# A change to a kernel

A Trainium2 kernel in raw Bass. Each change is traced through the code before it is run; then its result is given, and at the end why.

## The inputs

From the reference program:

~~~python
D_MODEL = 1024
BATCH = 1
SEQ = 512
DEPTH = 2
N_MIXERS = 2
POOL_WINDOWS = (2, 4, 8, 16)
N_POOL_GROUPS = len(POOL_WINDOWS)
POOL_GROUP_DIM = D_MODEL // N_POOL_GROUPS
HEAD_DIM = 64
N_HEADS = D_MODEL // HEAD_DIM
DIL_CONFIGS = ((128, 1), (512, 4), (2048, 16))
N_DIL_GROUPS = len(DIL_CONFIGS)
ATTN_WIDTH = N_HEADS * HEAD_DIM
QKV_WIDTH = N_DIL_GROUPS * 3 * ATTN_WIDTH
D_FF = 2816
MACARON_WEIGHT = 0.5
ALPHA = (2.0 * DEPTH) ** 0.25
BETA = (8.0 * DEPTH) ** -0.25
LN_EPS = 1e-5
MASK_VALUE = -1e30
N_A = DEPTH // 2
N_B = DEPTH - N_A
N_META = 16
A_EXPAND = 128
A_HEADS = D_MODEL // A_EXPAND
A_DV = D_MODEL // A_HEADS
A_CHUNK = 64
B_HEADS = 16
B_HDIM = D_MODEL // B_HEADS
Q_BLOCK = 128
FG_BIAS_INIT = 2.0
D_FF_2 = ((8 * D_MODEL // 3 + 63) // 64) * 64
CONV_W = 3
EPS = 1e-6
_drawn_inputs = setup_inputs
def setup_inputs(seed=0):
    out = dict(first_inputs(seed))
    for name, value in second_inputs(seed + 1).items():
        if name != "x":
            out[name + "_2"] = value
    return out
def setup_inputs(seed=0):
    import zlib
    import numpy as np
    out = dict(_drawn_inputs(seed))
    spreads = {}
    factors = {}
    for name, (base, spread) in spreads.items():
        noise = np.random.default_rng([zlib.crc32(name.encode()), seed]).standard_normal(out[name].shape)
        drawn = base * np.exp(spread * noise) if base else spread * noise
        out[name] = jnp.asarray(drawn.astype(out[name].dtype))
    for name, factor in factors.items():
        out[name] = (out[name] * factor).astype(out[name].dtype)
    return out
~~~

## The kernel

This version passes the check below. Parts that the changes do not touch are left out, as marked.

~~~python
from contextlib import ExitStack
import numpy as np
import concourse.bass as bass
from concourse import mybir
F32 = mybir.dt.float32
F32R = mybir.dt.float32r
ACT = mybir.ActivationFunctionType
ALU = mybir.AluOpType
AX_X = mybir.AxisListType.X
P = 128
D = 1024
KD = D // P
S = 512
META = 16
T = S + META
# ... lines 16 to 19 left out
RING = 4
AHEAD = 2
# ... lines 22 to 26 left out
PAD = 8
# ... lines 28 to 55 left out
PARAM, N_PARAM = param_columns()
# ... lines 57 to 66 left out
def constants():
# ... lines 68 to 71 left out
    for g, w in enumerate(POOL_WINDOWS):
        count = np.minimum(t + w // 2, S) - np.maximum(t - w // 2, 0)
# ... lines 74 to 83 left out
    for odd in range(2):
        first = query // R4 < (80 if odd else 48)
# ... lines 86 to 96 left out
def plan():
    stages = []
    at = dict(
        u0=0,
        t0=0,
# ... lines 102 to 104 left out
        x0=0,
# ... lines 106 to 118 left out
    def add(kind, counts={}, **more):
        lead = stages[-1].get("lead", 0) if stages else 0
        held = [st["halved"] for st in stages if "halved" in st][-1:] or [0]
        stages.append(dict(kind=kind, led=max(0, lead - AHEAD), held=held[0], **at, **more))
        for key, n in counts.items():
            at[key + "0"] += n
# ... lines 125 to 128 left out
        add(kind, dict(u=units, t=KD, z=halved, e=halved * len(chunks), **sums, **more.pop("counts")),
            chunks=chunks, halved=halved, lead=lead, **more)
    def project(source, src0, chunks, coef, l, j, lead, early=0):
# ... lines 132 to 134 left out
    def inputs(*outs):
        return dict(i=1, s=2 * KD, y=2 * KD, x=2 * KD) if outs else {}
# ... lines 137 to 139 left out
    def ffn2(l, lead, tok_in, tok_out, after, *outs):
        add("glu2", dict(u=2 * KF, t=2 * KF, c=KF, h=KF), l=l, tok=tok_in, tok_out=tok_out)
        project2(3 * KD, K_CHUNKS, lead, tok_out, after, *outs)
    def ffn1(l, j, lead):
        add("glu", dict(u=2 * KF, t=2 * KF, g=KF, h=KF))
        project("h", 0, K_CHUNKS, 0.5, l, j, lead)
    add("load", dict(x=2 * KD), lead=4)
    ffn1(0, 0, lead=4)
# ... lines 148 to 150 left out
    ffn1(0, 2, lead=4)
# ... lines 152 to 163 stand in the diff
    ffn2(1, 0, TAIL, S, "norm13")
# ... lines 165 to 167 left out
def weight_stream(w):
# ... lines 169 to 190 left out
    def ffn1(l, which):
        ffn(w[f"ffn{which}_w_gate"][l], w[f"ffn{which}_w_up"][l], w[f"ffn{which}_w_down"][l])
# ... lines 193 to 214 left out
    def ffn2(l):
        both, down = w["ffn_w_up_2"][l], w["ffn_w_down_2"][l]
        wide = [np.zeros((D, FF), np.float32) for _ in range(2)]
        wide[0][:, :FF2], wide[1][:, :FF2] = both[:, :FF2], both[:, FF2:]
        tall = np.zeros((FF, D), np.float32)
        tall[:FF2] = down
        ffn(wide[0], wide[1], tall)
# ... lines 222 to 234 left out
def build(nc, wstream, xT, metaT, params, consts, out):
    with ExitStack() as ctx:
# ... lines 237 to 254 left out
        par = at("par", [P, N_PARAM])
# ... lines 256 to 315 left out
        g_lb = at("g_lb", [P, 4, KD])
# ... lines 317 to 342 left out
        s_hi = sem("s_hi")
        s_lo = sem("s_lo")
        s_unit = sem("s_unit")
        s_evac = sem("s_evac")
# ... lines 347 to 360 left out
        s_xlo = sem("s_xlo")
# ... lines 362 to 382 left out
        G = {name: sem("s_g_" + name) for name in (
            "tab", "neg", "lb", "f", "k", "ln", "c", "eb", "enb", "d", "ed", "qin", "kin", "kout", "turn", "kt",
            "vt", "mt", "score", "clip", "at", "ds", "state", "o", "oe", "sq", "ms", "eps", "lnr", "rs", "og")}
# ... lines 386 to 391 left out
        def psv(slot, tok=S):
            if two_banks(tok):
                return ps[:, 2 * slot:2 * slot + 2, 0:tok // 2]
            return ps[:, 2 * slot, 0:S]
        def sbv(ap, tok=S):
# ... lines 397 to 408 left out
        def beside(st, k, tile=None, split=None):
# ... lines 410 to 426 left out
        def square_buffer(st, h, k):
            c = half_cols(st["tok"], h)
            if st["kind"] == "renorm":
                return (pair[:, 0, c], pair[:, 1, c], sums[:, 0, c], sums[:, 1, c])[k % SQUARES]
# ... lines 431 to 436 stand in the diff
            return 1 if h else 6
        def par_of(name, k):
            return par[:, PARAM[name] + k:PARAM[name] + k + 1]
        def scaled_of(name, k):
            return scaled[:, PARAM[name] + k:PARAM[name] + k + 1]
# ... lines 442 to 512 left out
        def _(pe):
# ... lines 514 to 521 left out
            def unit(u, slot, tile_slot, tok, src, k0, kn, first=True, last=True, ready=None, between=None):
                pe.wait_ge(s_lo, u + 1)
                for k in range(kn):
                    if ready is not None:
                        pe.wait_ge(ready[0], ready[1] + k)
                    for a, c0, n in halves(tok):
                        m = products(2 * tile_slot + a, slot, k, src, k0 + k, c0, n,
                                     first and k == 0, last and k == kn - 1)
                    if k == kn - 1:
                        m.then_inc(s_unit, 1)
                    if between is not None:
                        between(k)
            late, between = [], []
            def first_units(st, count, tok):
# ... lines 536 to 544 stand in the diff
                    c0, n = half_of(tok, h)
                    bank, at0 = (2 * j + h, 0) if two_banks(tok) else (2 * j, h * n)
                    return pe.matmul(ps[:, bank, at0:at0 + n], w[:, (st["u0"] + j) % RING, k, :],
                                     x[:, k, c0:c0 + n], start=start, stop=stop)
                for group, k, j in ((g, k, j) for g in first for k in range(KD) for j in g):
                    if k == 0:
                        pe.wait_ge(s_lo, st["u0"] + j + 1)
                    if j == 0:
                        pe.wait_ge(s_xhi, x0 + k + 1)
                    product(0, j, k, w_hi, hi, k == 0, False)
                    product(0, j, k, w_lo, hi, False, False)
                    for f in late:
                        f(j, k)
                for k in range(KD):
                    if k == ahead:
                        for f in between:
                            f()
                        between.clear()
                    pe.wait_ge(s_xlo, x0 + k + 1)
                    for j in range(count):
                        product(0, j, k, w_hi, lo, False, k == KD - 1)
                if st["t0"]:
                    pe.wait_ge(s_evac, st["t0"])
                second = [(k, j) for k in range(both) for j in range(count)] + \
                    [(k, j) for g in groups for k in range(both, KD) for j in g]
                for k, j in second:
                    if j == 0:
                        pe.wait_ge(s_xlo, x0 + KD + k + 1)
                    product(1, j, k, w_hi, hi, k == 0, False)
                    product(1, j, k, w_lo, hi, False, False)
                    m = product(1, j, k, w_hi, lo, False, k == KD - 1)
                    if k == KD - 1:
                        m.then_inc(s_unit, 1)
                late.clear()
# ... lines 579 to 590 left out
            def begin(st, n, ks):
                src, s_in, in0 = out_source(st)
# ... lines 593 to 601 left out
            def project(st):
                chunks, tok, halved = st["chunks"], st["tok"], st["halved"]
                src, s_in, in0 = out_source(st)
# ... lines 605 to 694 left out
            def attend1(st):
# ... lines 696 to 802 left out
                nxt = follower(st)
# ... lines 804 to 813 left out
            def hgrn(st):
# ... lines 815 to 862 left out
                    m.then_inc(G["ms"], 1)
# ... lines 864 to 876 stand in the diff
                step(1, 1, True, False)
# ... lines 878 to 882 left out
                nxt = follower(st)
                pe.wait_ge(s_evac, nxt["t0"] - 1)
# ... lines 885 to 887 left out
                pe.wait_ge(s_evac, nxt["t0"])
# ... lines 889 to 901 left out
            def fox_values(st):
                def turn(v):
                    pe.wait_ge(s_evac, st["t0"] + v + 2)
                    if v >= 2:
                        pe.wait_ge(FX["val"], v - 1)
                    for b in range(4):
                        pe.transpose(ps[:, 4 + v % 2, P * b:P * b + P],
                                     pair[:, v % 2, P * b:P * b + P], ident[:, :])
                    pe.transpose(ps[0:META, 6 + v % 2, 0:P], pair[:, v % 2, S:T], ident[:, :])\
                        .then_inc(FX["vtr"], 1)
                def turn_gates():
                    pe.wait_ge(FX["c"], 6)
                    for b in range(FB):
# ... lines 915 to 926 stand in the diff
                def head(half):
                    return slice(HD * half, HD * half + HD)
                def score(p, c):
                    if c == 0:
                        pe.wait_ge(s_evac, st["t0"] + 2 * p + 2)
# ... lines 932 to 944 left out
                def turn(p):
                    for half in range(2):
                        pe.wait_ge(FX["max"], 8 * p + 4 * half + 4)
                        for q in range(FB):
                            n = fox_keys(q)
                            x = f_max[:, half, P * q:P * q + n] if q else fox_x(p, half, 0, 0, P)
                            m = pe.transpose(fox_tops(half, q), x, ident[:, :])
                    m.then_inc(FX["turn"], 1)
# ... lines 953 to 995 left out
                for p in range(KD):
                    for j in range(2):
                        u, t = st["u0"] + 2 * p + j, st["t0"] + 2 * p + j
                        pe.wait_ge(s_evac, t)
                        def between(k):
# ... lines 1001 to 1013 left out
        def _(act):
            def split(u, slot):
                if isinstance(u, int) and u >= UNITS:
                    return
                act.wait_ge(s_load[slot], (u // RING + 1) * 16 if isinstance(u, int) else (u - slot) * 4 + 16)
                if not (isinstance(u, int) and u < RING):
                    act.wait_ge(s_unit, u - RING + 1)
                act.activation(w_hi[:, slot], raw[:, slot], ACT.Copy).then_inc(s_hi, 1)
            def split_ahead(st, i, per, j, ahead=AHEAD):
                if isinstance(i, int) and i == 0 and j < st.get("led", 0):
                    return
                u = st["u0"] + per * i + j + ahead
                split(u, u % RING if isinstance(u, int) else (st["u0"] + j + ahead) % RING)
# ... lines 1027 to 1060 left out
            def project(st):
# ... lines 1062 to 1085 left out
                def late_tile(q):
                    act.wait_ge(s_evac, st["t0"] + full + q + 1)
                    square(full + q, 1, full + m + q)
# ... lines 1089 to 1102 left out
                nxt = st["u0"] + len(chunks) * KD
                def lead(j):
                    if j < st["lead"]:
                        split(nxt + j, (nxt + j) % RING)
# ... lines 1107 to 1133 left out
                else:
# ... lines 1135 to 1144 left out
                    for q in range(1, m):
                        late_tile(q)
                mean_square(1)
                root(1)
                for k in range(KD):
# ... lines 1150 to 1156 stand in the diff
                    else:
# ... lines 1158 to 1163 stand in the diff
            def high_mixed(n):
                act.wait_ge(s_win, win_steps(n + 1))
                act.activation(h_hi[:, n, META:T], pair[:, n % 2, META:T], ACT.Copy).then_inc(s_hhi, 1)
            def pool_group(st):
                for v in range(2):
                    split(st["u0"] + v + AHEAD, (st["u0"] + v + AHEAD) % RING)
                    act.wait_ge(s_unit, st["u0"] + v + 1)
                    for n in range(4 * v, 4 * v + 4):
# ... lines 1172 to 1174 left out
                        act.wait_ge(s_evac, st["t0"] + n + 1)
                        act.activation(h_hi[:, KD + n, META:T], pair[:, n % 2, META:T], ACT.Copy).then_inc(s_hhi, 1)
            def attend1(st):
                def take(p, j):
                    w = 9 * p + j
                    act.wait_ge(s_unit, st["u0"] + w + 1)
                    src = ps[:, attend_bank(w), 0:S]
# ... lines 1182 to 1190 left out
                    if j not in (1, 6):
                        dst, src = by_residue(dst), in_order(src)
                    scale = HD ** -0.5 if j in (0, 2, 4) else 1.0
                    act.activation(dst, src, ACT.Copy, scale=scale).then_inc(s_evac, 1)
                def high(p):
                    act.wait_ge(A["att"], p + 1)
                    act.activation(att_hi[:, p, META:T], att[:, p, META:T], ACT.Copy).then_inc(A["hi"], 1)
# ... lines 1198 to 1208 left out
                def ahead(w):
# ... lines 1210 to 1222 left out
                nxt = follower(st)["u0"]
# ... lines 1224 to 1228 left out
            def glu2(st):
                def high(k, h):
                    act.wait_ge(s_h, h + 1)
                    act.activation(h_hi[:, bass.ds(k, 1), out].rearrange("p a t -> p (a t)"), pair[:, 1, out],
                                   ACT.Copy).then_inc(s_hhi, 1)
                tok, out = st["tok"], slice(T - st["tok_out"], T)
                def body(i):
                    for f in range(2):
# ... lines 1237 to 1249 stand in the diff
                        act.activation(sbv(upad2[:, 1, 2:], tok), psv(slot + 1, tok), ACT.Copy).then_inc(s_evac, 1)
# ... lines 1251 to 1256 left out
            def project2(st):
                chunks, full, m = st["chunks"], KD - st["halved"], st["halved"]
                tok = st["tok"]
                def take(k, h, before):
                    act.wait_ge(s_sum2, st["j0"] + 1 + before)
                    if h is None:
                        src = psv(k % RING, tok)
                        dst, sq = sbv(mix[:, k, :], tok), sbv(pair[:, 0, :], tok)
                    else:
                        src, c = half_bank(k % RING, tok, h), half_cols(tok, h)
                        dst, sq = mix[:, k, c], pair[:, 0, c]
                    act.activation(sq, src, ACT.Square).then_inc(s_mixed, 1)
                    act.activation(dst, src, ACT.Copy).then_inc(s_za if h == 0 else s_evac, 1)
                def late_tile(q):
                    act.wait_ge(s_unit, st["u0"] + len(chunks) * (full + q + 1))
                    take(full + q, 1, full + m + q)
# ... lines 1273 to 1291 left out
                nxt = st["u0"] + len(chunks) * KD
                def lead(j):
                    if j < st["lead"]:
                        split(nxt + j, (nxt + j) % RING)
                def squares(ks):
                    for k in ks:
                        square(st, 0, k)
                if m == 1:
                    squares((0,))
                    lead(1)
# ... lines 1302 to 1316 stand in the diff
                    roots(tok, other)
                    for k in range(KD):
                        high(st, 0, k)
                else:
                    for k in range(4):
                        high(st, 0, k)
# ... lines 1323 to 1332 left out
            def roots(tok, *which):
# ... lines 1334 to 1337 left out
                for h, _, _, _, s_step, done in which:
                    r = rstd[:, half_cols(tok, h)]
                    act.wait_ge(s_step, done + 1)
                    act.activation(r, r, ACT.Exp, scale=-0.5).then_inc(s_step, 1)
# ... lines 1342 to 1354 left out
            def high(st, h, k):
                act.wait_ge(s_y, st["y0"] + KD * h + k + 1)
                c = half_cols(st["tok"], h)
                act.activation(x_hi[:, k, c], mix[:, k, c], ACT.Copy).then_inc(s_xhi, 1)
            def renorm(st):
# ... lines 1360 to 1367 stand in the diff
                for k in range(KD):
                    high(st, 1, k)
            def hgrn(st):
                def products(n, odd):
                    out = (
                        lambda p: (past(act, G["qin"], n), act.activation(sbv(g_q, T), p, ACT.Copy)),
                        lambda p: (past(act, G["c"], n), act.activation(sbv(g_b, T), p, ACT.Sigmoid)),
                        lambda p: (past(act, G["turn"], n), act.activation(sbv(g_v, T), p, ACT.Copy)),
                        lambda p: (past(act, G["og"], 2 * n - 2 if not isinstance(n, int) or n > 1 else 0),
                                   act.activation(sbv(g_gate[:, odd, :], T), p, ACT.Silu)),
# ... lines 1378 to 1386 stand in the diff
                    act.activation(g_b[:, :], g_b[:, :], ACT.Ln).then_inc(G["ln"], 1)
                    act.wait_ge(G["c"], n + 1)
                    past(act, G["state"], NCH * n)
                    act.activation(g_eb[:, :], g_c[:, :], ACT.Exp).then_inc(G["eb"], 1)
                    past(act, G["score"], n)
                    act.activation(g_kin[:, :], g_c[:, :], ACT.Exp, scale=-1.0).then_inc(G["enb"], 1)
                    act.wait_ge(G["d"], n + 1)
                    act.activation(g_kout[:, :], g_kout[:, :], ACT.Exp).then_inc(G["ed"], 1)
                def copies(n):
                    act.wait_ge(G["turn"], n + 1)
# ... lines 1397 to 1401 left out
                def squares(n):
                    act.wait_ge(G["oe"], 2 * n + 2)
                    past(act, G["ms"], n)
                    act.activation(pair[:, 0, :], g_o[:, :], ACT.Square).then_inc(G["sq"], 1)
                def root(n):
# ... lines 1407 to 1409 left out
                    act.activation(g_rs[:, :], g_rs[:, :], ACT.Exp, scale=-0.5).then_inc(G["rs"], 1)
                def high(n):
                    act.wait_ge(G["og"], 2 * n + 2)
                    act.activation(h_hi[:, bass.ds(n, 1), :].rearrange("p a t -> p (a t)"), g_o[:, :], ACT.Copy)\
                        .then_inc(s_hhi, 1)
                def step(n, odd, before, before2):
# ... lines 1416 to 1419 left out
                    if before2:
                        root(n - 2)
                        high(n - 2)
# ... lines 1423 to 1425 left out
                    take(n, odd, 2)
# ... lines 1427 to 1434 stand in the diff
                step(3, 1, True, True)
# ... lines 1436 to 1438 left out
                nxt = follower(st)["u0"]
# ... lines 1440 to 1444 left out
                high(KD - 2)
                split(nxt + 3, (nxt + 3) % RING)
                squares(KD - 1)
                root(KD - 1)
                high(KD - 1)
# ... lines 1450 to 1458 stand in the diff
                        continue
# ... lines 1460 to 1464 left out
                    act.activation(sbv(pair[:, v % 2, :], T), src, ACT.Copy).then_inc(s_evac, 1)
                    if n == 1:
                        act.wait_ge(FX["c"], 1)
                        act.activation(z[:, 1, :], z[:, 1, :], ACT.Exp, scale=-1.0).then_inc(FX["c"], 1)
# ... lines 1469 to 1471 left out
            def fox(st):
# ... lines 1473 to 1498 left out
                def ahead(w):
# ... lines 1500 to 1520 left out
                def high(k):
                    act.wait_ge(FX["o"], 2 * (k + 1))
                    act.activation(h_hi[:, k, :], f_o[:, k, :], ACT.Copy).then_inc(s_hhi, 1)
# ... lines 1524 to 1529 left out
            run = dict(load=load, glu=glu, project=project, pool_in=pool_in,
                       pool_group=pool_group, attend1=attend1, glu2=glu2, project2=project2,
                       renorm=renorm, hgrn=hgrn, fox_values=fox_values, fox=fox)
# ... lines 1533 to 1536 left out
        def _(dve):
            def split(u, slot):
                if isinstance(u, int) and u >= UNITS:
                    return
                dve.wait_ge(s_hi, u + 1)
                if not (isinstance(u, int) and u < RING):
                    dve.wait_ge(s_unit, u - RING + 1)
                dve.tensor_tensor(w_lo[:, slot], raw[:, slot], w_hi[:, slot].bitcast(F32), ALU.subtract)\
                    .then_inc(s_lo, 1)
            def split_ahead(st, i, per, j, ahead=AHEAD):
                if isinstance(i, int) and i == 0 and j < st.get("led", 0):
                    return
                u = st["u0"] + per * i + j + ahead
                split(u, u % RING if isinstance(u, int) else (st["u0"] + j + ahead) % RING)
# ... lines 1551 to 1563 left out
            def glu(st):
                def body(i):
                    for f in range(2):
# ... lines 1567 to 1573 left out
                        split_ahead(st, i, 4, 2 * f + 1)
                        dve.wait_ge(s_hhi, st["h0"] + k + 1)
                        h = bass.ds(k, 1)
                        dve.tensor_tensor(h_lo[:, h, META:T].rearrange("p a t -> p (a t)"), pair[:, f, META:T],
                                          h_hi[:, h, META:T].rearrange("p a t -> p (a t)").bitcast(F32),
                                          ALU.subtract).then_inc(s_hlo, 1)
# ... lines 1580 to 1585 stand in the diff
                tok = st["tok"]
                cleared = st["q0"] + 1
# ... lines 1588 to 1592 left out
                def take(k, h, before, taken, count):
                    c = slice(META, T) if h is None else half_cols(S, h)
                    src = psv(k % RING) if h is None else half_bank(k % RING, S, h)
                    if k < st["early"]:
                        src = ps[:, early_bank(st, k), 0:S]
# ... lines 1598 to 1600 left out
                    dve.wait_ge(taken, count)
# ... lines 1602 to 1605 left out
                def late_tile(q):
                    dve.wait_ge(s_unit, st["u0"] + len(chunks) * (full + q + 1))
                    take(full + q, 1, full + m + q, s_evac, st["t0"] + full + q + 1)
# ... lines 1609 to 1644 left out
                nxt = st["u0"] + len(chunks) * KD
                def lead(j):
                    if j < st["lead"]:
                        split(nxt + j, (nxt + j) % RING)
# ... lines 1649 to 1657 left out
                if not st["scaled"]:
                    pairs(0, (4, 5))
# ... lines 1660 to 1665 stand in the diff
                    def second_half():
                        for k in range(KD):
# ... lines 1668 to 1701 left out
            def pool_in(st):
                def mixed(n):
# ... lines 1704 to 1707 left out
                    src, width, step = upad[:, n % 2, PAD - h:PAD - h + S + w - 1], S + w - 1, 1
                    while step < w:
# ... lines 1710 to 1713 left out
                        dve.tensor_tensor(dst, src[:, 0:width], src[:, step:step + width], ALU.add).then_inc(s_win, 1)
                        src, step, done = dst, 2 * step, done + 1
                    dve.wait_ge(s_win, done)
                    dst = win[:, done % 2, 0:S]
                    dve.tensor_tensor(dst, src, invc[:, g, :], ALU.mult).then_inc(s_win, 1)
                    done += 1
                    dve.wait_ge(s_win, done)
                    dve.tensor_tensor(pair[:, n % 2, META:T], dst, upad[:, n % 2, PAD:PAD + S], ALU.subtract)\
                        .then_inc(s_win, 1)
                def low(n):
                    dve.wait_ge(s_hhi, st["h0"] + n + 1)
                    dve.tensor_tensor(h_lo[:, n, META:T], pair[:, n % 2, META:T], h_hi[:, n, META:T].bitcast(F32),
# ... lines 1726 to 1732 stand in the diff
                low(KD - 1)
            def pool_group(st):
                for v in range(2):
                    split(st["u0"] + v + AHEAD, (st["u0"] + v + AHEAD) % RING)
                    for n in range(4 * v, 4 * v + 4):
                        dve.wait_ge(s_hhi, st["h0"] + n + 1)
                        dve.tensor_tensor(h_lo[:, KD + n, META:T], pair[:, n % 2, META:T],
                                          h_hi[:, KD + n, META:T].bitcast(F32), ALU.subtract).then_inc(s_hlo, 1)
            def attend1(st):
# ... lines 1742 to 1750 left out
                def add(p, plane):
                    dve.wait_ge(A["score"], 4 * p + plane + 1)
                    if plane == 0 and p >= 1:
                        dve.wait_ge(A["pv"], p)
                    for half in range(2):
                        x, b, y = scored[:, half, plane, :], bias[:, plane, :], ps[:, score_bank(plane, half), :]
                        if plane >= 2:
                            x, b, y = (by_query(ap)[:, :, near_cols(plane)] for ap in (x, b, y))
                        dve.scalar_tensor_tensor(out=x, in0=b, scalar=slope(p, half), in1=y, op0=ALU.mult, op1=ALU.add)\
                            .then_inc(A["add"], 1)
# ... lines 1761 to 1801 left out
                def ahead(w):
# ... lines 1803 to 1835 left out
                nxt = follower(st)["u0"]
# ... lines 1837 to 1840 left out
            def glu2(st):
# ... lines 1842 to 1845 left out
                def convolve(part, k, c):
                    q = "gv".index(part)
                    src, dst = upad2[:, q, c0:c0 + 2 + n_out], pair[:, q, out]
# ... lines 1849 to 1852 left out
                    dve.tensor_scalar(dst, src[:, 2:2 + n_out], tap(2), None, ALU.mult).then_inc(s_cv, 1)
                    for n in (1, 0):
                        dve.wait_ge(s_cv, done + 2 - n)
                        dve.scalar_tensor_tensor(out=dst, in0=src[:, n:n + n_out], scalar=tap(n), in1=dst,
                                                 op0=ALU.mult, op1=ALU.add).then_inc(s_cv, 1)
                def low(k):
                    dve.wait_ge(s_hhi, st["h0"] + k + 1)
                    h = bass.ds(k, 1)
                    dve.tensor_tensor(h_lo[:, h, out].rearrange("p a t -> p (a t)"), pair[:, 1, out],
                                      h_hi[:, h, out].rearrange("p a t -> p (a t)").bitcast(F32),
                                      ALU.subtract).then_inc(s_hlo, 1)
                def body(i):
# ... lines 1865 to 1874 stand in the diff
                        dve.wait_ge(s_evac, st["t0"] + 4 * i + 2 * f + 2)
                        if not (isinstance(k, int) and k < 1):
# ... lines 1877 to 1880 left out
                        dve.tensor_tensor(pair[:, 1, out], pair[:, 0, out], pair[:, 1, out], ALU.mult).then_inc(s_h, 1)
# ... lines 1882 to 1886 left out
            def project2(st):
# ... lines 1888 to 1895 left out
                def late_tile(q):
                    add_square(1, full + m + q)
# ... lines 1898 to 1901 left out
                    dve.scalar_tensor_tensor(out=mix[:, k, c], in0=mix[:, k, c], scalar=par_of(st["after"], k),
                                             in1=rstd[:, c], op0=ALU.mult, op1=ALU.mult).then_inc(s_mx, 1)
# ... lines 1904 to 1920 left out
                nxt = st["u0"] + len(chunks) * KD
                def lead(j):
                    if j < st["lead"]:
                        split(nxt + j, (nxt + j) % RING)
                def add(h, k, done):
                    c = half_cols(tok, h)
                    dve.wait_ge(s_mx, st["a0"] + KD * h + k + 1)
                    dve.tensor_tensor(res[:, k, c], res[:, k, c], mix[:, k, c], ALU.add).then_inc(done, 1)
                def second_half():
                    for k in range(KD + 1):
                        if k < KD:
                            normalise(1, k)
                        if k:
# ... lines 1934 to 1948 stand in the diff
                    lows(st, 0, range(KD))
                else:
                    lead(3)
                    lows(st, 0, (0, 1))
                    late_tile(3)
# ... lines 1954 to 1957 left out
            def inputs(st, h, with_lows=False):
                name, c = st["outs"][0], half_cols(st["tok"], h)
                dve.wait_ge(s_root2, 4 * st["i0"] + 2 * h + 2)
                for k in range(KD):
                    dve.scalar_tensor_tensor(out=mix[:, k, c], in0=res[:, k, c], scalar=par_of(name, k),
                                             in1=rstd[:, c], op0=ALU.mult, op1=ALU.mult).then_inc(s_y, 1)
                    if with_lows and k:
                        lows(st, h, (k - 1,))
                if with_lows:
                    lows(st, h, (KD - 1,))
            def lows(st, h, ks):
                c = half_cols(st["tok"], h)
                for k in ks:
                    dve.wait_ge(s_xhi, st["x0"] + KD * h + k + 1)
                    dve.tensor_tensor(x_lo[:, k, c], mix[:, k, c], x_hi[:, k, c].bitcast(F32),
# ... lines 1973 to 1999 stand in the diff
                                      ALU.mult, ALU.add).then_inc(G["f"], 1)
                    dve.wait_ge(G["f"], n + 1)
                    past(dve, G["kout"], n)
                    dve.tensor_scalar(g_k[:, :], g_b[:, :], -1.0, 1.0, ALU.mult, ALU.add).then_inc(G["k"], 1)
# ... lines 2004 to 2051 left out
                def gate(n, odd):
                    dve.wait_ge(G["rs"], n + 1)
                    dve.scalar_tensor_tensor(out=g_o[:, :], in0=g_o[:, :],
                                             scalar=par[:, bass.ds(n + PARAM["head_norm"], 1)], in1=g_rs[:, :],
                                             op0=ALU.mult, op1=ALU.mult).then_inc(G["og"], 1)
                    dve.wait_ge(G["og"], 2 * n + 1)
                    dve.tensor_tensor(g_o[:, :], g_o[:, :], g_gate[:, odd, :], ALU.mult).then_inc(G["og"], 1)
                def low(n):
                    dve.wait_ge(s_hhi, st["h0"] + n + 1)
                    h = bass.ds(n, 1)
                    dve.tensor_tensor(h_lo[:, h, :].rearrange("p a t -> p (a t)"), g_o[:, :],
                                      h_hi[:, h, :].rearrange("p a t -> p (a t)").bitcast(F32),
                                      ALU.subtract).then_inc(s_hlo, 1)
# ... lines 2065 to 2067 left out
                def with_eps(n, slot=2):
                    dve.wait_ge(G["ms"], n + 1)
                    past(dve, G["og"], 2 * n)
                    dve.tensor_scalar(sbv(g_rs, T), psv(slot, T), float(D // P), EPS, ALU.mult, ALU.add)\
                        .then_inc(G["eps"], 1)
# ... lines 2073 to 2083 stand in the diff
                    split(st["u0"] + 4 * n + 2 + AHEAD, (st["u0"] + 2 + AHEAD) % RING)
                    if before:
                        states(n - 1)
# ... lines 2087 to 2093 stand in the diff
                step(0, 0, False, False)
# ... lines 2095 to 2100 left out
                nxt = follower(st)["u0"]
# ... lines 2102 to 2112 left out
            def fox_values(st):
# ... lines 2114 to 2117 left out
                def gates(step):
# ... lines 2119 to 2125 left out
                    if step == 2:
                        dve.wait_ge(FX["c"], 4)
                        dve.scalar_tensor_tensor(out=z[:, 1, :], in0=z[:, 0, :], scalar=0.0, in1=z[:, 1, :],
                                                 op0=ALU.min, op1=ALU.subtract).then_inc(FX["c"], 1)
# ... lines 2130 to 2134 left out
                def query_input(k):
                    if k < KD:
                        dve.scalar_tensor_tensor(out=h_mix[:, k, :], in0=res[:, k, :], scalar=par_of("norm10", k),
                                                 in1=rstd[:, :], op0=ALU.mult, op1=ALU.mult).then_inc(s_y, 1)
                    if k >= 1:
                        dve.wait_ge(s_hhi, st["h0"] + k)
# ... lines 2141 to 2147 stand in the diff
                        store(n - 3)
                store(KD - 2)
                store(KD - 1)
                dve.wait_ge(FX["turnc"], 1)
                dve.tensor_scalar(f_negc[:, 0:4, :], ps[:, 3, 0:4 * HEADS].rearrange("p (b h) -> p b h", h=HEADS), -1.0,
                                  None, ALU.mult)
# ... lines 2154 to 2159 left out
            def fox(st):
# ... lines 2161 to 2209 left out
                def ahead(w):
# ... lines 2211 to 2244 left out
            run = dict(load=load, glu=glu, project=project, pool_in=pool_in,
                       pool_group=pool_group, attend1=attend1, glu2=glu2, project2=project2,
                       renorm=renorm, hgrn=hgrn, fox_values=fox_values, fox=fox)
# ... lines 2248 to 2251 left out
        def _(pool):
# ... lines 2253 to 2274 left out
            for n, st in enumerate(STAGES):
                if st["kind"] == "load":
                    load(st)
                if st["kind"] == "project":
                    pool.wait_ge(s_stat, 4 * st["n0"] + 4)
                if st["kind"] == "project2":
                    add_mixed(st)
                if st["kind"] == "pool_in":
# ... lines 2283 to 2290 stand in the diff
                    pool.wait_ge(s_xlo, st["x0"])
                    pool.dma_start(f_mask[:, :], consts[:, C_CAUSAL:C_CAUSAL + P]).then_inc(FX["tab"], 16)
                if st["kind"] == "glu2" and not st["c0"]:
                    pool.memset(upad2[:, :, 0:2], 0.0).then_inc(s_zero, 1)
                if st["kind"] == "attend1":
# ... lines 2296 to 2342 left out
~~~

## The check

Each version is built for the chip and then run in the instruction-level simulator with its race detector on. The run must end, and the outputs must be finite and agree with the reference within bounds. A version can fail by a data race, a semaphore race, a deadlock, NaN or inf, wrong values, a read of memory that it has not written, or a refusal by the build. The simulator fills memory that was never written with NaN and refuses most reads of bytes that still belong to an earlier tile.

## Change 1, to the kernel above

~~~diff
--- before.py
+++ after.py
@@ -152,12 +152,12 @@
     ffn1(1, 0, lead=4)
     add("attend1", dict(u=9 * KD, t=9 * KD))
     project("att", 0, (KD,), 1.0, 1, 1, lead=4, early=RING)
-    ffn1(1, 2, lead=2)
+    ffn1(1, 2, lead=4)
     outs = ("norm00",)
     add("renorm", inputs(*outs), outs=outs, tok=T)
     add("hgrn", dict(u=4 * KD, t=4 * KD, h=KD))
     project2(KD, (KD,), 4, T, "norm01", "norm02", early=RING)
-    ffn2(0, 2, T, T, "norm03", "kv_norm")
+    ffn2(0, 3, T, T, "norm03", "kv_norm")
     add("fox_values", dict(u=1 + KD, t=1 + KD, y=KD, h=KD))
     add("fox", dict(u=2 * KD, t=2 * KD, h=KD))
     project2(KD, (KD,), 4, TAIL, "norm11", "norm12")
@@ -431,6 +431,8 @@
             return (pair[:, 1, :], sums[:, 0, :])[k // 2 % 2][:, half_cols(st["tok"], k % 2)]
         def added_on_vector(st):
             return range(KD - 2, KD) if st["halved"] == 1 else range(0)
+        def at_start(i):
+            return isinstance(i, int) and i == 0
         def follower(st):
             return STAGES[STAGES.index(st) + 1]
         def mean_bank(h):
@@ -536,9 +538,11 @@
                 if st["t0"]:
                     pe.wait_ge(s_evac, st["t0"] - st["held"])
                     pe.wait_ge(s_za, st["z0"])
-                first, groups = (((0, 1, 2), (3,)), ((0, 1), (2, 3))) if count == 4 else (((0, 1),), ((0,), (1,)))
-                both = 3 if count == 4 else 6
-                ahead = (KD // 2 if count == 4 else 0) if between else KD
+                first, groups, both = {4: (((0, 1, 2), (3,)), ((0, 1), (2, 3)), 3),
+                                       3: (((0, 1, 2),), ((0,), (1, 2)), 4)}[count]
+                if not st["t0"] or st["kind"] == "hgrn":
+                    first = groups
+                ahead = (KD // 2 if st["kind"] == "glu2" else 0) if between else KD
                 hi, lo = x_src
                 x0 = st["x0"] - 2 * KD
                 def product(h, j, k, w, x, start, stop):
@@ -864,13 +868,15 @@
                 def step(n, odd, before, before2):
                     start = isinstance(n, int) and n == 0
                     if start:
-                        first_units(st, 2, T)
-                    for j in range(2 if start else 0, 4):
+                        first_units(st, 4, T)
+                    for j in range(0 if not start else 4, 4):
                         u, t = st["u0"] + 4 * n + j, st["t0"] + 4 * n + j
-                        pe.wait_ge(s_evac, t - 1)
+                        pe.wait_ge(s_evac, t - 1 if not (isinstance(n, int) and n == 1) else t - 3 + j)
                         unit(u, (st["u0"] + j) % RING, j % 2, T, x_src, 0, KD)
                         if j == 0 and before2:
                             mean_square(n - 2)
+                        if j == 1 and isinstance(n, int) and n == 1:
+                            pe.wait_ge(s_evac, st["t0"] + 4)
                         if j >= 1 and before:
                             (turn_and_score, state_steps, outputs)[j - 1](n - 1)
                 step(0, 0, False, False)
@@ -915,12 +921,15 @@
                         m = pe.transpose(ps[0:fox_keys(b), 3, HEADS * b:HEADS * b + HEADS],
                                          f_c[0:HEADS, P * b:P * b + fox_keys(b)], ident[0:HEADS, 0:HEADS])
                     m.then_inc(FX["turnc"], 1)
-                first_units(st, 2, T)
-                for n in range(2, 1 + KD):
+                first_units(st, 3, T)
+                for n in range(3, 1 + KD):
                     u, t = st["u0"] + n, st["t0"] + n
                     pe.wait_ge(s_evac, t - 1)
                     unit(u, u % RING, n % 2, T, x_src, 0, KD)
-                    turn(n - 2)
+                    if n == 3:
+                        pe.wait_ge(s_evac, t)
+                    turn(n - 3)
+                turn(KD - 2)
                 turn(KD - 1)
                 turn_gates()
             def fox(st):
@@ -1150,7 +1159,6 @@
                     affine(1, k)
             def pool_in(st):
                 for n in range(KD):
-                    split_ahead(st, 0, 1, n)
                     act.wait_ge(s_unit, st["u0"] + n + 1)
                     if n < 2:
                         act.wait_ge(s_pad, 1)
@@ -1158,6 +1166,8 @@
                         act.wait_ge(s_win, win_steps(n - 1))
                     act.activation(upad[:, n % 2, PAD:PAD + S], psv(n % RING), ACT.Copy)\
                         .then_inc(s_evac, 1)
+                    if n < KD - AHEAD:
+                        split(st["u0"] + n + RING, (st["u0"] + n) % RING)
                     if n >= 1:
                         high_mixed(n - 1)
                 high_mixed(KD - 1)
@@ -1237,13 +1247,16 @@
                         k = 2 * i + f
                         c = st["c0"] + k
                         slot = 2 * f
-                        split_ahead(st, i, 4, 2 * f)
+                        if f == 0 or not at_start(i):
+                            split_ahead(st, i, 4, 2 * f)
                         act.wait_ge(s_unit, st["u0"] + 4 * i + 2 * f + 1)
                         if not (isinstance(c, int) and c < 1):
                             act.wait_ge(s_cv, 6 * c - 3)
                         act.activation(sbv(upad2[:, 0, 2:], tok), psv(slot, tok), ACT.Copy).then_inc(s_evac, 1)
                         if not (isinstance(k, int) and k < 1):
                             high(k - 1, c - 1)
+                        if f == 0 and at_start(i):
+                            split(st["u0"] + RING, st["u0"] % RING)
                         split_ahead(st, i, 4, 2 * f + 1)
                         act.wait_ge(s_unit, st["u0"] + 4 * i + 2 * f + 2)
                         past(act, s_cv, 6 * c)
@@ -1302,15 +1315,15 @@
                     squares((1, 2, 3))
                     late_tile(0)
                     squares(range(4, KD))
+                    lead(2)
                 else:
                     late_tile(0)
                     lead(0)
-                    squares((0, 1, 2))
+                    squares((0, 1, 2, 3))
                     late_tile(1)
                     lead(1)
-                    squares((3, 4, 5))
+                    squares((4, 5, 6, 7))
                     late_tile(2)
-                    squares((6, 7))
                     lead(2)
                 roots(tok, (0, s_sqp, st["s0"] + KD, 2, s_root2, 4 * st["i0"]))
                 if m == 1:
@@ -1360,8 +1373,15 @@
                 root_of_layer, second_half = open_half
                 roots(st["tok"], (0, s_sqp, st["s0"] + KD, 2, s_root2, 4 * st["i0"]))
                 root_of_layer()
-                for k in range(KD):
+                nxt = follower(st)["u0"]
+                for k in range(4):
                     high(st, 0, k)
+                split(nxt + 2, (nxt + 2) % RING)
+                for k in range(4, KD):
+                    high(st, 0, k)
+                split(nxt + 3, (nxt + 3) % RING)
+                act.wait_ge(G["lb"], 3)
+                act.activation(g_lb[:, 0:2, :], g_lb[:, 0:2, :], ACT.Exp).then_inc(G["lb"], 1)
                 for k in range(KD):
                     second_half(k)
                 roots(st["tok"], (1, s_sqp, st["s0"] + 2 * KD, 3, s_root2, 4 * st["i0"] + 2))
@@ -1378,9 +1398,10 @@
                     )
                     return out
                 def take(n, odd, j):
-                    split(st["u0"] + 4 * n + j + AHEAD, (st["u0"] + j + AHEAD) % RING)
+                    if not (isinstance(n, int) and n == 0 and j < st["led"]):
+                        split(st["u0"] + 4 * n + j + AHEAD, (st["u0"] + j + AHEAD) % RING)
                     act.wait_ge(s_unit, st["u0"] + 4 * n + j + 1)
-                    p = psv(j % 2, T)
+                    p = psv(j if isinstance(n, int) and n == 0 else j % 2, T)
                     products(n, odd)[j](p)[1].then_inc(s_evac, 1)
                 def decays(n):
                     act.wait_ge(G["k"], n + 1)
@@ -1427,8 +1448,6 @@
                     take(n, odd, 3)
                     if before:
                         squares(n - 1)
-                act.wait_ge(G["lb"], 3)
-                act.activation(g_lb[:, 0:2, :], g_lb[:, 0:2, :], ACT.Exp).then_inc(G["lb"], 1)
                 step(0, 0, False, False)
                 step(1, 1, True, False)
                 step(2, 0, True, True)
@@ -1450,9 +1469,10 @@
             def fox_values(st):
                 z = f_z[:, :, :]
                 for n in range(1 + KD):
-                    split(st["u0"] + n + AHEAD, (st["u0"] + n + AHEAD) % RING)
+                    if n >= st["led"]:
+                        split(st["u0"] + n + AHEAD, (st["u0"] + n + AHEAD) % RING)
                     act.wait_ge(s_unit, st["u0"] + n + 1)
-                    src = psv(n % 2, T)
+                    src = psv(2 if n == 2 else n % 2, T)
                     if n == 0:
                         act.activation(sbv(z[:, 0, :], T), src, ACT.Identity,
                                        bias=par[:, PARAM["fg_b"]:PARAM["fg_b"] + 1]).then_inc(s_evac, 1)
@@ -1580,6 +1600,23 @@
                 body(0)
                 with dve.Fori(1, KF // 2) as i:
                     body(i)
+            one_less = 3
+            def bounds_begin():
+                l = [par[:, PARAM[f"lb{q}"]:PARAM[f"lb{q}"] + KD] for q in range(2)]
+                dve.tensor_tensor(g_lb[:, 2, :], l[0], l[1], ALU.max).then_inc(G["lb"], 1)
+                dve.wait_ge(G["lb"], 1)
+                for q in range(2):
+                    dve.tensor_tensor(g_lb[:, q, :], l[q], g_lb[:, 2, :], ALU.subtract).then_inc(G["lb"], 1)
+            def bounds_end():
+                dve.wait_ge(G["lb"], 4)
+                dve.tensor_tensor(g_lb[:, 2, :], g_lb[:, 0, :], g_lb[:, 1, :], ALU.add).then_inc(G["lb"], 1)
+                dve.wait_ge(G["lb"], 5)
+                dve.reciprocal(g_lb[:, 2, :], g_lb[:, 2, :]).then_inc(G["lb"], 1)
+                dve.wait_ge(G["lb"], 6)
+                dve.tensor_tensor(g_lb[:, 0, :], g_lb[:, 0, :], g_lb[:, 2, :], ALU.mult).then_inc(G["lb"], 1)
+                dve.wait_ge(G["lb"], 7)
+                dve.tensor_scalar(g_lb[:, one_less, :], g_lb[:, 0, :], -1.0, 1.0, ALU.mult, ALU.add)\
+                    .then_inc(G["lb"], 1)
             open_half = []
             def project(st):
                 chunks, full, m = st["chunks"], KD - st["halved"], st["halved"]
@@ -1660,6 +1697,7 @@
                     late_tile(0)
                     pairs(0, (6, 7))
                     lead(1)
+                    bounds_begin()
                     variance(1)
                     centre(1, 0)
                     centre(1, 1)
@@ -1726,7 +1764,8 @@
                                       ALU.subtract).then_inc(s_hlo, 1)
                 dve.wait_ge(s_tab, 16)
                 for n in range(KD):
-                    split_ahead(st, 0, 1, n)
+                    if n < KD - AHEAD:
+                        split(st["u0"] + n + RING, (st["u0"] + n) % RING)
                     mixed(n)
                     if n >= 1:
                         low(n - 1)
@@ -1865,10 +1904,13 @@
                     for f in range(2):
                         k = 2 * i + f
                         c = st["c0"] + k
-                        split_ahead(st, i, 4, 2 * f)
+                        if f == 0 or not at_start(i):
+                            split_ahead(st, i, 4, 2 * f)
                         dve.wait_ge(s_evac, st["t0"] + 4 * i + 2 * f + 1)
                         past(dve, s_h, c)
                         convolve("g", k, c)
+                        if f == 0 and at_start(i):
+                            split(st["u0"] + RING, st["u0"] % RING)
                         if not (isinstance(k, int) and k < 1):
                             low(k - 1)
                         split_ahead(st, i, 4, 2 * f + 1)
@@ -1934,15 +1976,20 @@
                             add(1, k - 1, s_add)
                 for k in range(KD):
                     normalise(0, k)
+                    if m > 1 and k == 3:
+                        late_tile(0)
                 if m == 1:
                     for k in added_on_vector(st):
                         add(0, k, s_addv)
                     late_tile(0)
                     lead(1)
+                    lead(2)
                 else:
-                    for q in range(3):
-                        late_tile(q)
-                        lead(q)
+                    late_tile(1)
+                    lead(0)
+                    lead(1)
+                    late_tile(2)
+                    lead(2)
                 inputs(st, 0)
                 if m == 1:
                     second_half()
@@ -1973,27 +2020,14 @@
                                       ALU.subtract).then_inc(s_xlo, 1)
             def renorm(st):
                 inputs(st, 0)
+                nxt = follower(st)["u0"]
+                for u in (nxt + 2, nxt + 3):
+                    split(u, u % RING)
                 open_half[0]()
                 lows(st, 0, range(KD))
+                bounds_end()
                 inputs(st, 1, True)
             def hgrn(st):
-                one_less = 3
-                def bounds():
-                    l = [par[:, PARAM[f"lb{q}"]:PARAM[f"lb{q}"] + KD] for q in range(2)]
-                    dve.tensor_tensor(g_lb[:, 2, :], l[0], l[1], ALU.max).then_inc(G["lb"], 1)
-                    dve.wait_ge(G["lb"], 1)
-                    for q in range(2):
-                        dve.tensor_tensor(g_lb[:, q, :], l[q], g_lb[:, 2, :], ALU.subtract).then_inc(G["lb"], 1)
-                    dve.wait_ge(G["lb"], 4)
-                    dve.tensor_tensor(g_lb[:, 2, :], g_lb[:, 0, :], g_lb[:, 1, :], ALU.add).then_inc(G["lb"], 1)
-                    dve.wait_ge(G["lb"], 5)
-                    dve.reciprocal(g_lb[:, 2, :], g_lb[:, 2, :]).then_inc(G["lb"], 1)
-                    dve.wait_ge(G["lb"], 6)
-                    dve.tensor_tensor(g_lb[:, 0, :], g_lb[:, 0, :], g_lb[:, 2, :], ALU.mult).then_inc(G["lb"], 1)
-                    dve.wait_ge(G["lb"], 7)
-                    dve.tensor_scalar(g_lb[:, one_less, :], g_lb[:, 0, :], -1.0, 1.0, ALU.mult, ALU.add)\
-                        .then_inc(G["lb"], 1)
-                    dve.wait_ge(G["lb"], 8)
                 def forget(n):
                     dve.wait_ge(s_evac, st["t0"] + 4 * n + 2)
                     dve.tensor_scalar(g_b[:, :], g_b[:, :], g_lb[:, one_less, bass.ds(n, 1)], g_lb[:, 0, bass.ds(n, 1)],
@@ -2073,11 +2107,13 @@
                 def step(n, odd, before, before2):
                     if before:
                         decays(n - 1)
-                    split(st["u0"] + 4 * n + 0 + AHEAD, (st["u0"] + 0 + AHEAD) % RING)
+                    if not at_start(n):
+                        split(st["u0"] + 4 * n + 0 + AHEAD, (st["u0"] + 0 + AHEAD) % RING)
                     if before2:
                         with_eps(n - 2)
                         finish(n - 2, odd)
-                    split(st["u0"] + 4 * n + 1 + AHEAD, (st["u0"] + 1 + AHEAD) % RING)
+                    if not at_start(n):
+                        split(st["u0"] + 4 * n + 1 + AHEAD, (st["u0"] + 1 + AHEAD) % RING)
                     forget(n)
                     if before:
                         clip(n - 1)
@@ -2087,7 +2123,7 @@
                     split(st["u0"] + 4 * n + 3 + AHEAD, (st["u0"] + 3 + AHEAD) % RING)
                     if before:
                         take(n - 1)
-                bounds()
+                dve.wait_ge(G["lb"], 8)
                 dve.wait_ge(G["tab"], 32)
                 dve.tensor_scalar(g_keep[:, 1, :], g_keep[:, 0, :], -1.0, None, ALU.mult).then_inc(G["neg"], 1)
                 dve.wait_ge(G["neg"], 1)
@@ -2141,7 +2177,8 @@
                         dve.tensor_tensor(h_lo[:, k - 1, :], h_mix[:, k - 1, :], h_hi[:, k - 1, :].bitcast(F32),
                                           ALU.subtract).then_inc(s_hlo, 1)
                 for n in range(1 + KD):
-                    split(st["u0"] + n + AHEAD, (st["u0"] + n + AHEAD) % RING)
+                    if n >= st["led"]:
+                        split(st["u0"] + n + AHEAD, (st["u0"] + n + AHEAD) % RING)
                     query_input(n)
                     gates(n - 1)
                     if n >= 3:
@@ -2283,8 +2320,7 @@
                     pool.memset(upad[:, :, :], 0.0).then_inc(s_pad, 1)
                     pool.dma_start(invc[:, :, :], consts[:, C_POOL:C_POOL + 4 * S].rearrange("p (g s) -> p g s", g=4))\
                         .then_inc(s_tab, 16)
-                if st["kind"] == "hgrn":
-                    pool.wait_ge(s_xlo, st["x0"])
+                if st["kind"] == "renorm":
                     pool.dma_start(g_chunk[:, :], consts[:, C_CHUNK:C_CHUNK + T]).then_inc(G["tab"], 16)
                     pool.dma_start(g_keep[:, 0, :], consts[:, C_KEEP:C_KEEP + S]).then_inc(G["tab"], 16)
                 if st["kind"] == "fox_values":
~~~

### Trace

1. The hunks, in order.
 - `plan`: `ffn1(1, 2, lead=2)` becomes 4, and the first `ffn2` lead 2 becomes 3.
 - New helper `at_start`.
 - PE `first_units`: grouping tables for counts 4 and 3, and `ahead`.
 - PE `hgrn`: four first units instead of two; `s_evac` waits in step 1.
 - PE `fox_values`: three first units; turns shifted by one.
 - ACT and DVE `pool_in`: splits of units u0+4 on, on ACT moved after the evacuation.
 - ACT and DVE `glu2`: unit u0+RING split earlier.
 - ACT and DVE `project2`: order of squares, late tiles and leads.
 - ACT and DVE `renorm`: splits of nxt+2 and nxt+3; the g_lb Exp and `bounds_end` move here.
 - ACT `hgrn` `take`: a `led` guard and PSUM slot j. DVE `hgrn` `step`: an `at_start` guard.
 - ACT and DVE `fox_values`: a `led` guard; slot 2 for n == 2.
 - DVE `project`: `bounds_begin`.
 - Pool: g_chunk and g_keep loads move to `renorm`, and the `s_xlo` wait goes.

2. Leads. `add` computes `lead = stages[-1].get("lead", 0)` and stores `led=max(0, lead - AHEAD)`. After a project with lead 4, the next stage has led 2; after lead 3, led 1. `fox_values` follows a `project2` with lead 3, so led = 1: unit u0+2 is split by `lead(2)`, now called on both engines in the printed branches. ACT and DVE both skip only n = 0, and go on with u0+3 at n = 1. That count agrees.

3. PE `fox_values`. `psv` with two banks per slot gives slot 0 banks 0-1, slot 1 banks 2-3, slot 2 banks 4-5. At n = 3 the unit uses slot 1 and waits `s_evac` t0+2, so slots 0 and 1 are read out. Does turn(0), writing banks 4 and 6, overwrite unit 2? `if n == 3: pe.wait_ge(s_evac, t)` asks for t0+3, which is unit 2's evacuation; ACT reads it with `psv(2 if n == 2 else n % 2, T)`. Closed.

4. PE `hgrn` banks. Four first units use banks 0-7, and ACT reads `psv(j ...)` for n = 0. Step 1, j = 0: t = t0+4, the wait is t-3+0 = t0+1, slot 0 is free. j = 1: t = t0+5, the wait is t0+3, slot 1 is free at t0+2. Then `pe.wait_ge(s_evac, st["t0"] + 4)` precedes `turn_and_score`, so slots 2 and 3 are read out before other work uses their banks. j = 2 waits t0+5, slot 0's next evacuation. Closed.

5. `glu2`, led 2 after lead 4. First trip: j = 0 and 1 are skipped by led; `split(st["u0"] + RING, ...)` does u0+4, formerly j = 2; f = 1 skips j = 2 and keeps j = 3, u0+5. ACT and DVE agree. The u0+4 split waits `s_unit` u0+1, already met there by the evacuated product. Closed.

6. `pool_in`. n = 0..5 split u0+4..u0+9, on both engines; with led 2 the old code covered the same units. The line that adds `pool_in` is left out, so the lead before it is not confirmed here.

7. `renorm` to `hgrn`. The project before `renorm` has lead 4. The printed call that follows is `add("renorm", inputs(*outs), outs=outs, tok=T)`, which gives no `lead`. `inputs` supplies counts only. Therefore renorm's own led is 2, but for `hgrn` `stages[-1]` is renorm, `.get("lead", 0)` is 0, and hgrn's led is max(0, 0-2) = 0. Does any consumer rely on led being 2?

8. ACT, hgrn n = 0: `if not (isinstance(n, int) and n == 0 and j < st["led"])`. With led = 0, j < 0 is false for every j, so the guard never skips. ACT splits in `renorm` u0+2 and u0+3, then in `take` j = 0..3 u0+2, u0+3, u0+4, u0+5. Units u0+2 and u0+3 are split twice. DVE: `renorm` does u0+2 and u0+3; in step 0 `if not at_start(n)` skips the first two, then come u0+4 and u0+5. The two engines no longer agree.

9. Is anything holding the repeated ACT split of u0+2? Its waits are `s_load[slot]` at that unit's load and `s_unit` at u0+2-4+1 = u0-1, both met long before. It then issues `act.activation(w_hi[:, slot], raw[:, slot], ACT.Copy)`. It comes after renorm's `high(st, 1, k)` and before ACT waits for `s_unit` u0+1. The PE, in `first_units(st, 4, T)`, waits `s_lo` u0+3, which the DVE's renorm split provides, and reads w_hi of slot (u0+2) % 4 in products `product(0, 2, k, w_hi, hi, ...)` and again in the second half. Its finish for j = 2 is `s_unit` u0+3, for which ACT does not wait. ACT's last `high` only shows that DVE made the inputs; DVE's inputs run from `s_root2` and do not show that the PE has finished w_hi. So a write and reads of the same w_hi slot are unordered.

10. Could the same values excuse it? The raw slot may be refilled: DVE's first split of u0+2 is the last planned reader of raw, and the load of u0+6 can follow it. The load queue's lines are left out, so that exact overlap is not asserted. The w_hi conflict needs no unseen line, since a rewrite beside a read is an unordered access whatever the bytes. The Trainium skill, in its architecture overview, says engines run in parallel, order only through semaphores, and that unsynced concurrent access to the same memory is a hazard.

11. Counts. After renorm `s_hi` is u0+4. The duplicate u0+2 makes u0+5, and DVE's split of u0+4 waits exactly `s_hi` u0+5. Thus DVE may compute `w_lo = raw - w_hi` for u0+4 before ACT has written that w_hi: DVE's other waits are load-independent (`s_unit` u0+1). ACT's real u0+4 split comes at `take` j = 2, after two further units. Another unordered pair, now on data with different values. Only ACT increments `s_hi`, in its own order, so this is a miscount and not two incrementers meeting one wait. No wait is left short, so nothing stops.

12. Remaining places. g_lb: begin gives 1, 2, 3; ACT waits 3, adds 4; `bounds_end` goes to 8; DVE's `hgrn` waits 8. In renorm ACT's Exp precedes `second_half`, and DVE waits 4 after `lows`, which needs only ACT's earlier highs: no cycle. The new vector operands are SBUF columns of equal shapes, legal. The Pool loads lose the `s_xlo` wait; whether g_chunk or g_keep shares bytes with a live buffer is in left-out allocation lines.

13. Weighing. The double split in ACT `hgrn` occurs on every schedule, since led is fixed at 0 when the plan is built. It first meets the PE's reads of the same w_hi slot, then the DVE's early reading. Wrong values could follow, but the race detector should report the unordered access first. The Pool loads are only a possible second fault. A data race is forecast.

Verdict before the run: it fails with a data race (chance of passing: 6 in 100).

### Result

The version failed with a data race.

~~~text
RaceCondition: Single-core race (core 0)
READ(raw_49) without proper synchronization with prior op WRITE(raw_49) that updates s_load0 to 1520, but this READ only waited on s_load0 >= 1504. The prior op is SDMA packets on HWDGE queue of SP (qSPDynamicHW) engines 0,1,2,3,4,5,6,7,8,9,10,11,12,13,14,15 (#389 on engine 0).
Prior Instruction I-156 :  SP DMACopy out=[dt.float32@raw_49_set:[[4096, 128], [1, 1024]], R64[SP_bcreg0_lo:SP_bcreg0_hi]] in=[dt.float32@wstream_set:R[SP_tmp_154][[1024, 128], [1, 1024]], R64[SP_bcreg0_lo:SP_bcreg0_hi]] queue=qSPDynamicHW mode=Copy oob_is_err=True cce_op=AluOpType.bypass single_packet=False ant_dge_precooked=True  update:S[s_load0]+=16
Current Instruction I-17251 : ACT Activation wait:S[s_unit]>=369 out=[dt.float32r@w_hi_50_set:[[4096, 128], [1, 1024]]] in=[dt.float32@raw_49_set:[[4096, 128], [1, 1024]], 0, 1, 0] func=ActivationFunctionType.Copy  update:S[s_hi]++1
~~~

## Trying a fix

Steps 7 to 9 found it: `led` 0 repeats ACT's split of u0+2. The wait `s_unit` >= 369 and 1504 on `s_load0` name unit 372, likely u0+2; 1520 is unit 376's refill. ACT's guard must skip j < `AHEAD`, as DVE's `at_start` guards already do.

~~~diff
--- before.py
+++ after.py
@@ -1399,5 +1399,5 @@
                     return out
                 def take(n, odd, j):
-                    if not (isinstance(n, int) and n == 0 and j < st["led"]):
+                    if not (at_start(n) and j < AHEAD):
                         split(st["u0"] + 4 * n + j + AHEAD, (st["u0"] + j + AHEAD) % RING)
                     act.wait_ge(s_unit, st["u0"] + 4 * n + j + 1)
~~~

ACT now splits u0+2 and u0+3 only in `renorm`, and `take` continues with u0+4 and u0+5, exactly the order on DVE, so `s_hi` again counts units. No semaphore or space is added. The remaining risks are left-out lines: where `g_chunk`, `g_keep` and `g_lb` lie, now written earlier, and whether the preceding `project` itself splits more than two leading units. A pass is more likely than not. Chance of passing: 82 in 100.

The patched version passed the check.

The run confirms that ACT's repeated splits were the reported fault; the patch cures it and gives up nothing of the change. That the unit is u0+2 rests on left-out plan lines, as "likely" says. The moved Pool loads and the earlier `g_lb` work passed only together with the rest, so no hunk is proven alone, and the patched version was not run on a chip. No other printed guard needs mending.

## Why change 1 failed

`add` reads `stages[-1].get("lead", 0)`, so a lead reaches only the stage directly after it; `renorm` carries none on to `hgrn`. In the passing kernel before the change, among the printed lines only `take` and `step` split u0+2 and u0+3, once per engine.

A chip would be harmed too, depending on timing (not run): by the code, `w_hi` of u0+2 can be rewritten from another unit's bytes while the PE reads it.

The trace in hindsight. The forecast was right. Steps 7 and 8 decided it. Step 13 is false in "It first meets the PE's reads of the same w_hi slot": the reported pair is ACT's read of raw against the DMA that refills that slot. Step 10 left exactly that overlap open, since the load lines are left out; the message settles it. The `w_hi` conflict and the early `s_hi` count of steps 9 and 11 follow from the code but appear in no message; the patched version has neither, because the repeat is gone. The moved Pool loads doubted in step 12 remain in the patched version, which passed the check.

To carry over. When a change splits units ahead in a new stage, work out the next stage's `led` from the stage directly before it, and list on ACT and DVE separately which units each splits, so that each engine splits each unit exactly once.
